# A change to a kernel

A Trainium2 kernel in Tile for eight cores. Each change is traced through the code before it is run; then its result is given, and at the end why.

## The inputs

From the reference program:

~~~python
D_MODEL = 1024
BATCH = 1
SEQ = 256
DEPTH = 2
CTX_LEN = 256
GRID_W = 64
N_MIXERS = 2
N_HEADS = 8
HEAD_DIM = 64
V_DIM = 2 * HEAD_DIM
QK_WIDTH = N_HEADS * 2 * HEAD_DIM
V_WIDTH = N_HEADS * V_DIM
ROPE_THETA = 10000.0
ROPE_PAIRS = HEAD_DIM // 4
N_FOURIER_GROUPS = 4
FOURIER_GROUP = D_MODEL // N_FOURIER_GROUPS
D_FF = 2816
N_MOD = 9
Q_BLOCK = 128
EPS = 1e-6
N_ATTN_LAYERS = (DEPTH + N_MIXERS - 1) // N_MIXERS
N_FOURIER_LAYERS = DEPTH // N_MIXERS
kernel_name = "hybrid_diffattn_fnet_macaron_dit_block"
_drawn_inputs = setup_float32
def setup_float32(seed: int = 0) -> dict:
    key = jax.random.key(0)
    ks = jax.random.split(key, 24)
    nrm = jax.random.normal
    f32 = jnp.float32
    NA, NF = N_ATTN_LAYERS, N_FOURIER_LAYERS
    return {
        "x": nrm(ks[0], (BATCH, SEQ, D_MODEL), f32),
        "c": nrm(ks[1], (BATCH, D_MODEL), f32),
        "ctx": nrm(ks[2], (BATCH, CTX_LEN, D_MODEL), f32),
        "c_ctx": nrm(ks[3], (D_MODEL,), f32),
        "norm_g": 1.0 + 0.05 * nrm(ks[4], (DEPTH, 3, D_MODEL), f32),
        "w_mod": 0.5 * nrm(ks[5], (DEPTH, D_MODEL, N_MOD * D_MODEL), f32) * D_MODEL ** -0.5,
        "b_mod": 0.01 * nrm(ks[6], (DEPTH, N_MOD * D_MODEL), f32),
        "ffn1_w_gu": nrm(ks[7], (DEPTH, D_MODEL, 2 * D_FF), f32) * D_MODEL ** -0.5,
        "ffn1_w_d": nrm(ks[8], (DEPTH, D_FF, D_MODEL), f32) * D_FF ** -0.5,
        "ffn2_w_gu": nrm(ks[9], (DEPTH, D_MODEL, 2 * D_FF), f32) * D_MODEL ** -0.5,
        "ffn2_w_d": nrm(ks[10], (DEPTH, D_FF, D_MODEL), f32) * D_FF ** -0.5,
        "attn_w_qkv": nrm(ks[11], (NA, D_MODEL, 2 * QK_WIDTH + V_WIDTH), f32) * D_MODEL ** -0.5,
        "attn_w_o": nrm(ks[12], (NA, V_WIDTH, D_MODEL), f32) * V_WIDTH ** -0.5,
        "attn_q_g": 1.0 + 0.05 * nrm(ks[13], (NA, HEAD_DIM), f32),
        "attn_k_g": 1.0 + 0.05 * nrm(ks[14], (NA, HEAD_DIM), f32),
        "attn_lam_q1": 0.1 * nrm(ks[15], (NA, HEAD_DIM), f32),
        "attn_lam_k1": 0.1 * nrm(ks[16], (NA, HEAD_DIM), f32),
        "attn_lam_q2": 0.1 * nrm(ks[17], (NA, HEAD_DIM), f32),
        "attn_lam_k2": 0.1 * nrm(ks[18], (NA, HEAD_DIM), f32),
        "attn_sub_g": 1.0 + 0.05 * nrm(ks[19], (NA, V_DIM), f32),
        "fourier_w": nrm(ks[20], (NF, D_MODEL, D_MODEL), f32) * D_MODEL ** -0.5,
    }
def setup_float32(seed=0):
    import zlib
    import numpy as np
    out = dict(_drawn_inputs(seed))
    spreads = {}
    factors = {'norm_g': 2.694,
     'b_mod': 3.318,
     'attn_q_g': 8.0,
     'attn_k_g': 8.0,
     'attn_lam_q1': 6.559,
     'attn_lam_k1': 8.0,
     'attn_lam_q2': 6.974,
     'attn_lam_k2': 8.0,
     'attn_sub_g': 4.837}
    for name, (base, spread) in spreads.items():
        noise = np.random.default_rng([zlib.crc32(name.encode()), seed]).standard_normal(out[name].shape)
        drawn = base * np.exp(spread * noise) if base else spread * noise
        out[name] = __import__('jax').numpy.asarray(drawn.astype(out[name].dtype))
    for name, factor in factors.items():
        out[name] = (out[name] * factor).astype(out[name].dtype)
    return out
def setup_inputs():
    return {k: jnp.asarray(v).astype(jnp.bfloat16) for k, v in setup_float32(0).items()}
~~~

## The kernel

This version passes the check below. Parts that the changes do not touch are left out, as marked.

~~~python
import math
import numpy as np
import ml_dtypes
import concourse.bass as bass
from concourse import mybir
A8 = ("core_a", "core_b", "hbm")
ALU = mybir.AluOpType
AF = mybir.ActivationFunctionType
AX = mybir.AxisListType
F32, F16, BF, I32 = mybir.dt.float32, mybir.dt.float16, mybir.dt.bfloat16, mybir.dt.int32
GRP = [list(range(8))]
FF = 352
MT = ((0, 128), (128, 128), (256, 96))
def input_shard_spec():
    return {
        "c": (None, A8),
        "c_ctx": (A8,),
        "w_mod": (None, A8, None),
        "ffn1_w_d": (None, A8, None),
        "ffn2_w_d": (None, A8, None),
        "attn_w_o": (None, A8, None),
        "fourier_w": (None, None, A8),
    }
def _consts():
    n = np.arange(256)
    ang = 2 * np.pi * np.outer(n, n) / 256
    C = (np.cos(ang) / 16).reshape(2, 128, 256).transpose(1, 0, 2).reshape(128, 512)
    S = (np.sin(ang) / 16).reshape(2, 128, 256).transpose(1, 0, 2).reshape(128, 512)
# ... lines 29 to 37 left out
    cols = np.tile(np.arange(64, dtype=np.float32), 4)
# ... lines 39 to 41 left out
    ct = np.zeros((128, 256), np.float32)
    st = np.zeros((128, 256), np.float32)
    for p in range(128):
        ax, hh, i = (p // 32) % 2, (p // 16) % 2, p % 16
        ct[p] = cos[:, ax, i]
        st[p] = sin[:, ax, i] * (-1.0 if hh == 0 else 1.0)
    kf = np.concatenate([ct, st], axis=1).astype(np.float32)
    return k16, kbf, kf
def kernel(tc, ins, outs):
    nc = tc.nc
    V, S, P, T, Y = nc.vector, nc.scalar, nc.gpsimd, nc.tensor, nc.sync
    ET = mybir.EngineType
    NOSYNC = mybir.DependencyInfo(mybir.DependencyClass.NoSync, mybir.DependencyReason.DATA)
    SYNC = mybir.DependencyInfo(mybir.DependencyClass.Sync, mybir.DependencyReason.DATA)
# ... lines 56 to 58 left out
    with tc.sbuf_pool(name="sb", bufs=1) as sb, tc.sbuf_pool(name="wk", bufs=2) as wk, tc.psum_pool(name="ps", bufs=1) as ps, tc.manual_schedule(engines={ET.PE, ET.Activation, ET.DVE, ET.SP, ET.Pool}):
        def bank(tag, bufs, dt=F32):
            return ps.tile([128, 512] if dt == F32 else [128, 1024], dt, tag=tag, bufs=bufs, name=tag)
        def gu_bank(dt=F32):
            return bank("gu", 3, dt)
        def dn_bank(dt=F32):
            return bank("dn", 3, dt)
        def sm_bank(dt=F32):
            return bank("sm", 2, dt)
        MW = {"m0": 32, "m1": 64, "m2": 24, "m3": 72}
        order = "m0 m1 p0 p1 h0 p0 h1 p1 h0 h1 m2 p0 p1 h0 h1 m3 p0 h0 p1 h1 p0 h0 s0 p1 h1 s1 f h0 h1 q0 q1 o0 o1".split()
        loads = []
        last = {}
        paced = [0]
        def ld(out, in_, after=None):
            i = Y.dma_start(out=out, in_=in_)
            if paced[0]:
                tc.add_manual_dep(i.ins, loads[-paced[0]].ins.name, SYNC, reason="pace")
            if after is not None:
                tc.add_manual_dep(i.ins, after.ins.name, SYNC, reason="pace")
            loads.append(i)
            return i
        craw = sb.tile([128, 2], BF, name="craw")
        doh = nc.inline_tensor(np.repeat(np.eye(8, dtype=np.float32), 128, axis=0), name="doh")
        dsel = nc.inline_tensor(np.tile(np.eye(16), (8, 1)).astype(np.float16), name="dsel")
        wm0 = sb.tile([128, 9216], BF, tag="wm", name="wm0")
        k16 = sb.tile([128, 1792], F16, name="k16s")
        kbf = sb.tile([128, 512], BF, name="kbfs")
        kfl = sb.tile([128, 512], F32, name="kfls")
        id16, perm16 = k16[:, 0:128], k16[:, 128:256]
        idbf, blk64, on1024, on128 = kbf[:, 0:128], kbf[:, 128:256], kbf[:, 256:384], kbf[:, 384:512]
        xt = [wk.tile([128, 1024], BF, tag="rv", bufs=4, name=f"xt{g}") for g in range(4)]
        xo = sb.tile([64, 1024], BF, name="xo")
        bm = sb.tile([72, 2, 128], BF, name="bm")
        ng = sb.tile([48, 128], BF, name="ng")
        tok = [ins["ctx"][0][0:128, :], ins["ctx"][0][128:256, :], ins["x"][0][0:128, :], ins["x"][0][128:256, :]]
        wgu, wd = {}, {}
        def ld_gu(l, f, parts=1):
            w = sb.tile([128, 8, 2, FF], BF, name=f"wgu{l}{f}")
            wgu[l, f] = w
            n = 8 // parts
            out = []
            for j in range(2):
                src = ins[f"ffn{f}_w_gu"][l][:, bass.ds(pid * FF + j * 2816, FF)].rearrange("(k p) f -> p k f", p=128)
                for q in range(parts):
                    out.append(lambda o=w[:, q * n:(q + 1) * n, j, :], s=src[:, q * n:(q + 1) * n, :], **kw: ld(o, s, **kw))
            return out
        def ld_d(l, f, **kw):
            w = sb.tile([128, 3, 1024], BF, name=f"wd{l}{f}")
            ld(w[:, 0:2, :], ins[f"ffn{f}_w_d"][l][0:256, :].rearrange("(k p) f -> p k f", p=128), **kw)
            ld(w[0:96, 2, :], ins[f"ffn{f}_w_d"][l][256:352, :])
            wd[l, f] = w
        S.dma_start(out=craw[:, 0:1], in_=ins["c"][0].rearrange("(p o) -> p o", o=1))
        S.dma_start(out=craw[:, 1:2], in_=ins["c_ctx"].rearrange("(p o) -> p o", o=1))
# ... lines 113 to 121 left out
        eps = sb.tile([128, 1], F32, name="eps")
        V.memset(eps[:], 1e-6)
        mhalf = sb.tile([128, 1], F32, name="mhalf")
        V.memset(mhalf[:], -0.5)
        epsr = sb.tile([1, 128], F32, name="epsr")
        V.memset(epsr[:], 1e-6)
        ones1 = sb.tile([1, 128], F32, name="ones1")
        V.memset(ones1[:], 1.0)
        wz = sb.tile([128, 128], F16, name="wz")
        V.memset(wz[:], 0.0)
        def warm(n, tile=None):
            tile = sm_bank() if tile is None else tile
            for _ in range(n):
                T.matmul(tile[:, 0:128], lhsT=wz[:], rhs=wz[:], start=True, stop=True)
        def rsqrt(out, v, w, name):
            t = wk.tile([128, w], F32, tag=f"rs_t{w}", name=name + "t")
            u = wk.tile([128, w], F32, tag=f"rs_u{w}", name=name + "u")
# ... lines 139 to 150 left out
            V.scalar_tensor_tensor(out, u[:], 1.5, out, ALU.add, ALU.mult)
        def run(*gens):
            gens = list(gens)
            while gens:
                for g in list(gens):
                    if next(g, StopIteration) is StopIteration:
                        gens.remove(g)
        def late(g, n):
            for _ in range(n):
                yield
            yield from g
        opened = []
        def out_tile(kind):
            c = kind[0]
            if c == "p":
                return wk.tile([128, 8, 128], F16, tag="rv", bufs=4, name="rv")
            if c == "h":
                return wk.tile([128, 8, 8, 16], F16, tag="hall", bufs=4, name="hall")
            if c == "m":
                return sb.tile([128, 8, MW[kind]], F32, name="mr" + kind)
            if c == "s":
                return wk.tile([128, 1], F32, tag="rft", name="rft")
            if c == "q":
                return wk.tile([128, 1024], F16, tag="rv", bufs=4, name="rq")
            if c == "f":
                return sb.tile([128, 8, 2, 16], F16, name="fr")
            return wk.tile([128, 1024], BF, tag="xr", name="oall")
        def view(kind, t):
            if kind[0] == "h":
                return t[:].rearrange("p r a t -> p r (a t)")
            if kind[0] == "f":
                return t[:].rearrange("p a h t -> p a (h t)")
            return t[:]
        def open_next():
            if not order or opened:
                return
            kind = order.pop(0)
            t = out_tile(kind)
            o = view(kind, t)
            cm = tc.collective(replica_groups=GRP, shared_outs=[o], sems=1, stream=kind)
            opened.append((kind, t, o, cm, cm.__enter__()))
        def exchange(kind, in_):
            open_next()
            k2, t, o, cm, cc = opened.pop()
            assert k2 == kind, (k2, kind)
            c = kind[0]
            pat = dict(rearrange="R p S f -> S p R f") if c in "pf" else dict(rearrange="R (S t) f -> S (R t) f") if c == "q" else dict(repeat="R p f -> S (R p) f" if c in "os" else "R p f -> S p R f")
            inc = cc.remote_dma_broadcast_einops(o, in_, remote_sem=cc.sems[0], **pat)
            cc.wait_inc(cc.sems[0], inc, acquire=[o])
            cm.__exit__(None, None, None)
            open_next()
            return t
        wms = [wm0]
        cs = sb.tile([128, 2], F16, name="cs")
        S.activation(cs[:], craw[:], AF.Silu)
        cop = {}
        cz = sb.tile([128, 32], F16, name="cz")
        P.memset(cz[:], 0.0)
        S.copy(cz[:, 0:1], cs[:, 0:1])
        def mods_partial(l, b0, b1, nv, name, stream):
            n = b1 - b0
            pm = sm_bank()
            for b in range(b0, b1):
                T.matmul(pm[:, (b - b0) * nv:(b - b0 + 1) * nv], lhsT=wms[l][:, b * 128:(b + 1) * 128], rhs=cs[:, 0:nv], start=True, stop=True)
            mine = sb.tile([128, n * nv], F32, name=name + "p")
            cop[name] = V.tensor_copy(mine[:], pm[:, 0:n * nv])
            return exchange(stream, mine[:])
        def mods_tail(l, n, n1):
            pm = gu_bank()
            mine = sb.tile([128, n], F32, name="m1p")
            for b in range(n):
                T.matmul(pm[:, b:b + 32], lhsT=wms[l][:, b * 128:(b + 1) * 128], rhs=cz[:], start=True, stop=True)
                if b == n1:
                    yield
            yield
            V.tensor_copy(mine[:], pm[:, 0:n])
            yield exchange("m3", mine[:])
        bt = sb.tile([128, 2, 72], F32, name="bt")
        gt = sb.tile([128, 2, 3, 8], F32, name="gt")
        md = {(0, 0): sb.tile([128, 9, 8], F32, name="md00"), (0, 1): sb.tile([128, 9, 8], F32, name="md01"), (1, 0): sb.tile([128, 9, 8], F32, name="md10")}
        md16 = {}
        coef = {}
        def mods_finish(l, every, b0, b1, nv):
            n = b1 - b0
            tot = sb.tile([128, n * nv], F32, name=f"mt{l}{b0}")
            last["tot"] = V.tensor_reduce(tot[:], every[:].rearrange("p r f -> p f r"), AX.X, ALU.add)
            for v in reversed(range(nv)):
                V.tensor_tensor(md[l, v][:].rearrange("p k a -> p (k a)")[:, b0:b1], tot[:].rearrange("p (n v) -> p n v", v=nv)[:, :, v], bt[:, l, b0:b1], ALU.add)
        def mod_ab(l, v, j):
            a = sb.tile([128, 8], F32, name=f"ca{l}{v}{j}")
            V.scalar_tensor_tensor(a[:], md[l, v][:, 3 * j + 1, :], 1.0, gt[:, l, j, :], ALU.add, ALU.mult)
            coef[l, v, j] = (a, md[l, v][:, 3 * j, :])
        def mod_b16(l, j, vs):
            W = 32 if len(vs) == 1 else 2
            t = sb.tile([128, 8, W], F16, name=f"sh{l}{j}")
            if W > 2:
                P.memset(t[:], 0.0)
            for i, v in enumerate(vs):
                V.tensor_scalar(t[:, :, i], md[l, v][:, 3 * j, :], 16.0 if (l, j) == (1, 1) else 1.0, None, ALU.mult)
            md16[l, j] = t
        def mod_gate(l, v, j):
            if j == 1:
                coef[l, v, "g", j] = md[l, v][:, 5, :]
            else:
                g = sb.tile([128, 8], F32, name=f"cg{l}{v}{j}")
                V.tensor_scalar(g[:], md[l, v][:, 3 * j + 2, :], 8.0 if (l, j) == (0, 0) else 0.5, None, ALU.mult)
                coef[l, v, "g", j] = g[:]
        ss = [sb.tile([128, 1], F32, name=f"ss{g}") for g in range(4)]
        r0 = [sb.tile([128, 1], F32, name=f"r0{g}") for g in range(4)]
        xT = {}
        def stat(g, eng):
            junk = wk.tile([128, 1024], F16, tag="junk", name="junk")
            if eng is S:
                S.activation(junk[:], xt[g][:], AF.Square, scale=1 / 32, accum_out=ss[g][:])
            else:
                V.scalar_tensor_tensor(junk[:], xt[g][:], 1 / 1024, xt[g][:], ALU.mult, ALU.mult, accum_out=ss[g][:])
            if g == 0:
                V.tensor_scalar(ss[g][:], ss[g][:], 1e-6, None, ALU.add)
                run(rsqrt(r0[g][:], ss[g][:], 1, "r0n"))
            else:
                P.tensor_scalar(ss[g][:], ss[g][:], 1e-6, None, ALU.add)
                P.tensor_tensor(r0[g][:], ss[g][:], mhalf[:], ALU.pow)
        def xnorm_v(g):
            xr = wk.tile([128, 1024], F16, tag="xr", name="xr")
            V.tensor_scalar(xr[:], xt[g][:], r0[g][:], None, ALU.mult)
            return xr
        xrs = {}
        def xnorm(g, split=False):
            xr = xrs.pop(g) if g in xrs else xnorm_v(g)
            pxs = [dn_bank(F16), dn_bank(F16)] if split else [dn_bank(F16)] * 2
            for a in range(8):
                T.transpose(pxs[a // 4][:, a * 128:(a + 1) * 128], xr[:, a * 128:(a + 1) * 128], id16)
            xT[g] = pxs
        h0 = [wk.tile([128, 8, 8, 16], F16, tag="hall", bufs=4, name=f"h0{g}").rearrange("p r a t -> p (r a t)").rearrange("p (a q) -> p a q", a=8) for g in range(4)]
        def h0_evac(g, eng):
            a_, b_ = coef[0, 1 if g < 2 else 0, 0]
            for a in KO:
                src = xT[g][a // 4][:, a * 128:(a + 1) * 128]
                if eng is V or (eng is None and a < 4):
                    V.tensor_scalar(h0[g][:, a, :], src, a_[:, a:a + 1], b_[:, a:a + 1], ALU.mult, ALU.add)
                else:
                    S.activation(h0[g][:, a, :], src, AF.Identity, bias=b_[:, a:a + 1], scale=a_[:, a:a + 1])
        KO = (0, 4, 1, 5, 2, 6, 3, 7)
# ... lines 294 to 315 left out
        wq = sb.tile([128, 8, 3, 128], BF, name="wq")
# ... lines 317 to 329 left out
        qkg = sb.tile([128, 2], BF, name="qkg")
        sg = sb.tile([128, 1], BF, name="sg")
        lamv = sb.tile([1, 4, 64], BF, name="lamv")
        wo = sb.tile([128, 1024], BF, name="wo")
        gu11, gu12 = [], []
        def late_loads(after):
            Y.dma_start(out=sel[:], in_=dsel[:, :])
            Y.dma_start(out=oh[:], in_=doh[bass.ds(pid * 128, 128), :])
            paced[0] = 3
            for k, i in enumerate(ld_gu(0, 2, 2)):
                i(**(dict(after=after) if k == 0 else {}))
            wm1 = sb.tile([128, 9216], BF, tag="wm", name="wm1")
            wms.append(wm1)
            for j in range(6):
                ld(wm1[:, j * 1536:(j + 1) * 1536], ins["w_mod"][1][:, j * 1536:(j + 1) * 1536])
            ld(k16[:, 256:1792], d16[:, 256:1792])
            ld(wf[:], ins["fourier_w"][0].rearrange("(g k p) f -> p g k f", g=4, p=128))
            ld_d(0, 2)
            gu11.extend(ld_gu(1, 1, 2))
            paced[0] = 2
        def loads_3():
            gu11[0](after=last["sl"])
            gu11[1]()
            gu11[2]()
            gu11[3]()
            ld_d(1, 1)
            gu12.extend(ld_gu(1, 2, 2))
        def loads_4():
            gu12[0](after=last["sl"])
            paced[0] = 3
            gu12[1]()
            gu12[2]()
            gu12[3]()
        def loads_5():
            ld_d(1, 2, after=last["sl"])
        wf = sb.tile([128, 4, 2, 128], BF, name="wf")
        oh = sb.tile([128, 8], F32, name="oh")
        sel = sb.tile([128, 16], F16, name="sel")
        own5 = sb.tile([128, 1], F32, name="own5")
# ... lines 369 to 376 left out
        def tick(n=1):
            for _ in range(n):
                if bg and next(bg[0], StopIteration) is StopIteration:
                    bg.pop(0)
        def flush():
            while bg:
                tick()
        def gu_mm(mi, rhs, l, f, mid=None):
            m0, mw = MT[mi]
            pg = gu_bank()
            for j in range(2):
                for i, k in enumerate(KO):
                    T.matmul(pg[0:mw, j * 128:(j + 1) * 128], lhsT=wgu[l, f][:, k, j, m0:m0 + mw], rhs=rhs(k), start=(i == 0), stop=(i == 7))
                if j == 0 and mid is not None:
                    mid()
            return pg
        def gu_vec(act, mi, pg, bias=None):
            mw = MT[mi][1]
            sl = wk.tile([128, 128], F32, tag="sl", bufs=3, name="sl")
            if bias is None:
                S.activation(sl[0:mw, :], pg[0:mw, 0:128], AF.Silu)
                V.scalar_tensor_tensor(act[0:mw, mi, :], pg[0:mw, 128:256], 0.0625, sl[0:mw, :], ALU.mult, ALU.mult)
            else:
                last["sl"] = S.activation(sl[0:mw, :], pg[0:mw, 0:128], AF.Silu, bias=bias[0:mw, mi:mi + 1])
                V.scalar_tensor_tensor(act[0:mw, mi, :], pg[0:mw, 128:256], bias[0:mw, 3 + mi:4 + mi], sl[0:mw, :], ALU.add, ALU.mult)
        def ffn_gu(rhs, l, f, between=()):
            act = wk.tile([128, 3, 128], F16, tag="act", bufs=3, name="act")
            between = list(between)
            for mi in range(3):
                gu_vec(act, mi, gu_mm(mi, rhs, l, f))
                if between:
                    b = between.pop(0)
                    if b is not None:
                        b()
            return act
        def ffn_bias2(l, f, j, mk):
            pm = mk()
            for jj in range(2):
                for mi, (m0, mw) in enumerate(MT):
                    c = jj * 3 + mi
                    for k in range(8):
                        T.matmul(pm[0:mw, c * 32:c * 32 + 32], lhsT=wgu[l, f][:, k, jj, m0:m0 + mw], rhs=md16[l, j][:, k, :], start=(k == 0), stop=(k == 7))
            yield
            t = sb.tile([128, 6], F32, name=f"gb{l}{f}")
            for c0, c1, mw in ((0, 2, 128), (2, 3, 96), (3, 5, 128), (5, 6, 96)):
                V.tensor_scalar(t[0:mw, c0:c1], pm[0:mw, c0 * 32:c1 * 32:32], 1.0, None, ALU.mult)
            yield t
        def ffn_bias(l, f, j, mk):
            b = ffn_bias2(l, f, j, mk)
            next(b)
            return next(b)
        def down(act, w, kts, gate, stream, mid=None, mk=None):
            part = wk.tile([128, 8, 8, 16], F16, tag="part", bufs=3, name="part")
            pds = [(mk or dn_bank)(), (mk or dn_bank)()]
            n = len(kts)
            early = [(h, i) for h in range(2) for i in range(n - 1)]
# ... lines 433 to 439 left out
            for a in range(4):
                S.activation(part[:, :, a, :], pds[0][:, a * 128:(a + 1) * 128].rearrange("p (s t) -> p s t", s=8), AF.Identity, scale=gate[:, a:a + 1])
            V.tensor_tensor(part[:].rearrange("p s a t -> p a s t")[:, 4:8], pds[1][:].rearrange("p (a s t) -> p a s t", a=4, s=8), gate[:, 4:8, None, None].to_broadcast([128, 4, 8, 16]), ALU.mult)
            return exchange("p" + stream, part[:].rearrange("p s a t -> p s (a t)"))
        def ffn_down(act, l, f, gate, stream, mid=None):
            return down(lambda mi, mw: act[0:mw, mi, :], lambda mi, mw, a: wd[l, f][0:mw, mi, a * 128:(a + 1) * 128], [(i, m[1]) for i, m in enumerate(MT)], gate, stream, mid)
        def resid_sum(rv, xr):
            psu = sm_bank()
            for r in range(8):
                T.matmul(psu[:, 0:128], lhsT=id16, rhs=rv[:, r, :], start=(r == 0), stop=(r == 7))
            return V.tensor_tensor(xr[:].rearrange("p a t -> p (a t)"), xr[:].rearrange("p a t -> p (a t)"), psu[:, 0:128], ALU.add)
        st = ("0", "1")
        acts = [None] * 4
        hA = [None] * 4
        def normA(g):
            a_, b_ = coef[0, 1 if g < 2 else 0, 1]
            resid_sum(rvs[g], xres[g])
            sq = wk.tile([128, 8, 16], BF, tag="sq", bufs=3, name="sq")
            S.activation(sq[:], xres[g][:], AF.Square)
            xa = wk.tile([128, 8, 16], F32, tag="xaf", name="xaf")
            V.tensor_tensor(xa[:], xres[g][:], a_[:, :, None].to_broadcast([128, 8, 16]), ALU.mult)
            yield
            pm = sm_bank()
            for a in range(8):
                T.matmul(pm[:, 0:16], lhsT=on1024, rhs=sq[:, a, :], start=(a == 0), stop=(a == 7))
            rr = wk.tile([128, 16], F32, tag="rr", bufs=3, name="rr")
            S.activation(rr[:], pm[:, 0:16], AF.Ln, bias=eps[:])
            S.activation(rr[:], rr[:], AF.Exp, scale=-0.5)
            V.tensor_tensor(xa[:], xa[:], rr[:, None, :].to_broadcast([128, 8, 16]), ALU.mult)
            xs = wk.tile([128, 8, 16], F16, tag="xa", bufs=3, name="xs")
            last["xs"] = V.tensor_tensor(xs[:], xa[:], b_[:, :, None].to_broadcast([128, 8, 16]), ALU.add)
            hA[g] = exchange("h" + st[g % 2], xs[:].rearrange("p a t -> p (a t)"))
        rvs = [None] * 4
        xres = []
        def own_rows():
            po = sm_bank(BF)
            for a in range(8):
                T.transpose(po[:, a * 64:(a + 1) * 64], xo[:, a * 128:(a + 1) * 128], idbf[0:64, 0:64])
            for g in range(4):
                t = sb.tile([128, 8, 16], F32, name=f"xres{g}")
                V.tensor_copy(t[:], po[:, 0:512].rearrange("p (a q) -> p a q", a=8)[:, :, g * 16:(g + 1) * 16])
                xres.append(t)
        mm = {}
        def m01_send():
            mm["01"] = mods_partial(0, 16, 48, 2, "m01", "m1")
        gf = sb.tile([128, 2, 2], F32, name="gf")
        qkg16 = sb.tile([128, 2], F16, name="qkg16")
        def qk_gains():
            V.tensor_copy(qkg16[:], qkg[:])
            pgx = sm_bank()
            T.matmul(pgx[:, 0:2], lhsT=id16, rhs=qkg16[:], start=True, stop=True)
            T.matmul(pgx[:, 2:4], lhsT=perm16, rhs=qkg16[:], start=True, stop=True)
            V.tensor_copy(gf[:].rearrange("p s j -> p (s j)"), pgx[:, 0:4])
            V.tensor_scalar(gf[:, :, 0], gf[:, :, 0], 0.125, None, ALU.mult)
        lp = sb.tile([1, 2, 64], F32, name="lp")
        ls = sb.tile([1, 2], F32, name="ls")
        le = sb.tile([1, 2], F32, name="le")
        nl = sb.tile([1, 1], F32, name="nl")
        sgs = sb.tile([128, 1], F32, name="sgs")
        def lam_1():
            V.tensor_tensor(lp[:], lamv[:, 0::2, :], lamv[:, 1::2, :], ALU.mult)
            V.tensor_reduce(ls[:], lp[:], AX.X, ALU.add)
            V.tensor_scalar(sgs[:], sg[:], 0.8, None, ALU.mult)
        stat(2, S)
        acts[0] = ffn_gu(lambda k: h0[0][:, k, :], 0, 1, between=(None, lambda: xrs.update({2: xnorm_v(2)})))
        stat(3, S)
        acts[1] = ffn_gu(lambda k: h0[1][:, k, :], 0, 1, between=(lambda: (xnorm(2), h0_evac(2, V)), lambda: (m01_send(), loads_2(cop["m01"]), xrs.update({3: xnorm_v(3)})), lambda: xnorm(3)))
        acts[2] = ffn_gu(lambda k: h0[2][:, k, :], 0, 1, between=(lambda: h0_evac(3, V), None, own_rows))
        mods_finish(0, mm["01"], 16, 48, 2)
        for v in (1, 0):
            mod_gate(0, v, 0)
            mod_ab(0, v, 1)
        mod_gate(0, 0, 1)
        rvs[0] = ffn_down(acts[0], 0, 1, coef[0, 1, "g", 0], st[0])
        acts[3] = ffn_gu(lambda k: h0[3][:, k, :], 0, 1, between=(qk_gains, lam_1))
        S.preload_act_table_set("natural_log_exp_and_others")
        S.activation(le[:], ls[:], AF.Exp)
        ctab = sb.tile([128, 2, 2, 256], F32, name="ctab")
        for s in range(2):
            for j in range(2):
                V.tensor_scalar(ctab[:, s, j, :], kfl[:, s * 256:(s + 1) * 256], gf[:, s, j:j + 1], None, ALU.mult)
        rvs[1] = ffn_down(acts[1], 0, 1, coef[0, 1, "g", 0], st[1])
        V.scalar_tensor_tensor(nl[:], le[:, 1:2], -0.2, le[:, 0:1], ALU.add, ALU.subtract)
        na = [normA(g) for g in range(4)]
        next(na[0])
        rvs[2] = ffn_down(acts[2], 0, 1, coef[0, 0, "g", 0], st[0], lambda: run(na[0]))
        next(na[1])
        rvs[3] = ffn_down(acts[3], 0, 1, coef[0, 0, "g", 0], st[1], lambda: run(na[1]))
        gb = {}
        qk = sb.tile([128, 2, 256], F16, name="qk")
        kc = sb.tile([128, 256], F16, name="kc")
        vtok = sb.tile([128, 4, 128], F16, name="vtok")
        def proj(g):
            pk = dn_bank()
            js = (1, 2) if g < 2 else (0, 1, 2)
            for j in js:
                for k in range(8):
                    T.matmul(pk[:, j * 128:(j + 1) * 128], lhsT=wq[:, k, j, :], rhs=hA[g][:, :, k, :], start=(k == 0), stop=(k == 7))
            return pk
        def qkv(g, pk):
            n0 = 1 if g < 2 else 0
            nn = 2 - n0
            t0 = (g % 2) * 128
            W = nn * 128
            r16 = wk.tile([128, 2, 128], F16, tag="r16", name="r16")
            sq = wk.tile([128, 2, 128], BF, tag="hsq", name="hsq")
            S.activation(sq[:, n0:2, :], pk[:, n0 * 128:256].rearrange("p (j t) -> p j t", t=128), AF.Square)
            V.tensor_copy(r16[:, n0:2, :], pk[:, n0 * 128:256].rearrange("p (j t) -> p j t", t=128))
            vT = wk.tile([128, 128], F16, tag="vT", name="vT")
            S.copy(vT[:], pk[:, 256:384])
            yield
            if g >= 2:
                psw = gu_bank()
                T.matmul(psw[:, 0:256], lhsT=perm16, rhs=r16[:].rearrange("p j t -> p (j t)"), start=True, stop=True)
            pm = sm_bank()
            T.matmul(pm[:, 0:W], lhsT=blk64, rhs=sq[:, n0:2, :].rearrange("p j t -> p (j t)"), start=True, stop=True)
            yield
            r = wk.tile([128, 2, 128], F32, tag="hr", name="hr")
            rf = r[:, n0:2, :].rearrange("p j t -> p (j t)")
            S.activation(rf, pm[:, 0:W], AF.Ln, bias=eps[:])
            S.activation(rf, rf, AF.Exp, scale=-0.5)
            if g >= 2:
                warm(12)
                m1 = wk.tile([128, 2, 128], F32, tag="m1", name="m1")
                m2 = wk.tile([128, 2, 128], F32, tag="m2", name="m2")
                V.tensor_tensor(m1[:], r16[:], ctab[:, 0, :, t0:t0 + 128], ALU.mult)
                V.tensor_tensor(m2[:], psw[:, 0:256].rearrange("p (j t) -> p j t", j=2), ctab[:, 1, :, t0:t0 + 128], ALU.mult)
                V.tensor_tensor(m1[:], m1[:], m2[:], ALU.add)
                V.tensor_tensor(qk[:, :, t0:t0 + 128], m1[:], r[:], ALU.mult)
            else:
                V.scalar_tensor_tensor(kc[:, t0:t0 + 128], r16[:, 1, :], gf[:, 0, 1:2], r[:, 1, :], ALU.mult, ALU.mult)
            yield
            pv = sm_bank(F16)
            T.transpose(pv[:, 0:128], vT[:], id16)
            S.copy(vtok[:, g, :], pv[:, 0:128])
        pq = sb.tile([128, 8, 2, 128], F16, name="pq")
        def fold(s, mk):
            pps = []
            for mt in range(2):
                pp = mk()
                pps.append(pp)
                for kt in range(2):
                    o = 256 + s * 512 + kt * 256 + mt * 128
                    T.matmul(pp[:].rearrange("p (g f) -> p g f", g=4), lhsT=k16[:, o:o + 128], rhs=wf[:, :, kt, :], start=(kt == 0), stop=(kt == 1))
            yield
            V.tensor_copy(pq[:, 0::2, s, :], pps[0][:].rearrange("p (g f) -> p g f", g=4))
            S.copy(pq[:, 1::2, s, :], pps[1][:].rearrange("p (g f) -> p g f", g=4))
        pks = [proj(0)]
        next(na[2])
        run(na[2])
        pks.append(proj(1))
        next(na[3])
        run(na[3])
        late_loads(last["xs"])
        pks.append(proj(2))
        m02 = mods_partial(0, 48, 72, 1, "m02", "m2")
        q0, q1, q2 = [qkv(g, pks[g]) for g in range(3)]
        next(q0)
        next(q1)
        run(q0, q1)
        next(q2)
        next(q2)
        pks.append(proj(3))
        run(q2, late(qkv(3, pks[3]), 0))
        mods_finish(0, m02, 48, 72, 1)
        mod_ab(0, 0, 2)
        mod_gate(0, 0, 2)
        mod_b16(0, 2, (0,))
        pnl = sm_bank()
        T.matmul(pnl[:, 0:1], lhsT=ones1[:], rhs=nl[:], start=True, stop=True)
        nlam = sb.tile([128, 1], F32, name="nlam")
        V.tensor_copy(nlam[:], pnl[:, 0:1])
        es, dg = {}, {}
        def scores(qb, c):
            pS = dn_bank() if (qb, c) == (1, 1) else gu_bank()
            q_ = qk[c * 64:(c + 1) * 64, 0, qb * 128:(qb + 1) * 128]
            T.matmul(pS[:, 0:256], lhsT=q_, rhs=kc[c * 64:(c + 1) * 64, :], start=True, stop=True)
            T.matmul(pS[:, 256:512], lhsT=q_, rhs=qk[c * 64:(c + 1) * 64, 1, :], start=True, stop=True)
            nm = wk.tile([128, 1], F32, tag="nm", bufs=4, name="nm")
            V.tensor_reduce(nm[:], pS[:], AX.X, ALU.max, negate=True)
            yield
            e = wk.tile([128, 512], F16, tag="e", bufs=4, name="e")
            z = wk.tile([128, 1], F32, tag="z", bufs=4, name="z")
            S.activation(e[:], pS[:], AF.Exp, bias=nm[:], accum_out=z[:])
            yield
            yield
            r = wk.tile([128, 1], F32, tag="rz", bufs=4, name="rz")
            V.reciprocal(r[:], z[:])
            d = wk.tile([128, 128], F16, tag="dg", bufs=4, name="dg")
            if c == 0:
                V.tensor_scalar(d[:], id16, r[:], None, ALU.mult)
            else:
                V.tensor_scalar(d[:], id16, r[:], nlam[:], ALU.mult, ALU.mult)
            es[qb, c], dg[qb, c] = e, d
        on, pTs, aTs, pOs, ros = {}, {}, {}, {}, {}
        def att_t(qb):
            pT = [sm_bank(), sm_bank()] if qb == 0 else [dn_bank(), dn_bank()]
            for c in range(2):
                for kb in range(4):
                    T.matmul(pT[kb // 2][:, (kb % 2) * 128:(kb % 2 + 1) * 128], lhsT=es[qb, c][:, kb * 128:(kb + 1) * 128], rhs=dg[qb, c][:], start=(c == 0 and kb % 2 == 0), stop=(c == 1 and kb % 2 == 1))
            aT = wk.tile([128, 512], F16, tag="aT", name="aT")
            S.copy(aT[:, 0:256], pT[0][:, 0:256])
            V.tensor_copy(aT[:, 256:512], pT[1][:, 0:256])
            aTs[qb] = aT
        def att_pv(qb):
            pO = gu_bank()
            for kb in range(4):
                T.matmul(pO[:, 0:128], lhsT=vtok[:, kb, :], rhs=aTs[qb][:, kb * 128:(kb + 1) * 128], start=(kb == 0), stop=(kb == 3))
            osq = wk.tile([128, 128], BF, tag="osq", name="osq")
            S.activation(osq[:], pO[:, 0:128], AF.Square)
            pOs[qb] = pO, osq
        def att_rms(qb):
            pm = sm_bank()
            T.matmul(pm[:, 0:128], lhsT=on128, rhs=pOs[qb][1][:], start=True, stop=True)
            ro = wk.tile([128, 128], F32, tag="ro", name="ro")
            S.activation(ro[:], pm[:, 0:128], AF.Ln, bias=eps[:])
            S.activation(ro[:], ro[:], AF.Exp, scale=-0.5)
            t = wk.tile([128, 128], F16, tag="on", name="on")
            V.scalar_tensor_tensor(t[:], pOs[qb][0][:, 0:128], sgs[:], ro[:], ALU.mult, ALU.mult)
            on[qb] = t
        def att_out(qb, mk):
            rvs[2 + qb] = down(lambda mi, mw: on[qb][:], lambda mi, mw, a: wo[:, a * 128:(a + 1) * 128], [(0, 128)], coef[0, 0, "g", 1], st[qb], mk=mk)
        run(scores(0, 0), late(scores(0, 1), 0), late(scores(1, 0), 1), late(scores(1, 1), 1))
        gb[0, 2] = ffn_bias(0, 2, 2, dn_bank)
        warm(6, gu_bank())
        att_t(0)
        att_t(1)
# ... lines 667 to 669 left out
        att_rms(1)
        warm(10, gu_bank())
        att_out(0, dn_bank)
        att_out(1, gu_bank)
        S.preload_act_table(AF.Silu)
        m1g = mods_tail(1, 72, 48)
        next(m1g)
        run(fold(0, sm_bank))
        def none():
            pass
        RC = 0.4464307894023197
        def rms_mm(pm, sq):
            T.matmul(pm, lhsT=epsr[:], rhs=ones1[:, 0:16], start=True, stop=False)
            for a in range(8):
                T.matmul(pm, lhsT=on1024, rhs=sq[:, a, :], start=False, stop=(a == 7))
        def rsqrt2(out, v, w):
            t = wk.tile([128, w], F32, tag=f"rs_t{w}", name="rt_")[0:out.shape[0], :]
            V.tensor_scalar(out.bitcast(I32), v.bitcast(I32), -0.5, 1596981248.0, ALU.mult, ALU.add)
            yield
            V.tensor_tensor(t, out, out, ALU.mult)
            yield
            V.tensor_tensor(t, t, v, ALU.mult)
            yield
            V.scalar_tensor_tensor(t, t, -3.1110840511271336, t, ALU.add, ALU.mult)
            yield
            V.scalar_tensor_tensor(out, t, 4.351175813981286, out, ALU.add, ALU.mult)
            yield
        rF = {}
        def normf(g):
            resid_sum(rvs[g], xres[g])
            xs = wk.tile([128, 8, 16], F16, tag="xa", bufs=3, name="xs")
            V.tensor_tensor(xs[:], xres[g][:], coef[1, 0, 1][0][:, :, None].to_broadcast([128, 8, 16]), ALU.mult)
            hA[g] = exchange("h" + st[g % 2], xs[:].rearrange("p a t -> p (a t)"))
            sq = wk.tile([128, 8, 16], BF, tag="sq", bufs=3, name="sq")
            S.activation(sq[:], xres[g][:], AF.Square)
            yield
            pm = sm_bank()
            T.matmul(pm[0:16, 0:1], lhsT=epsr[:, 0:16], rhs=ones1[:, 0:1], start=True, stop=False)
            for a in range(8):
                T.matmul(pm[0:16, 0:1], lhsT=sq[:, a, :], rhs=on1024[:, 0:1], start=False, stop=(a == 7))
            yield
            rr = wk.tile([128, 1], F32, tag="rrf", name="rrf")
            yield from rsqrt2(rr[0:16, :], pm[0:16, 0:1], 1)
            rF[g] = exchange("s" + st[g % 2], rr[0:16, :])
        def norm(g, j, l):
            resid_sum(rvs[g], xres[g])
            sq = wk.tile([128, 8, 16], BF, tag="sq", bufs=3, name="sq")
            S.activation(sq[:], xres[g][:], AF.Square)
            xa = wk.tile([128, 8, 16], F32, tag="xaf", name="xaf")
            V.tensor_tensor(xa[:], xres[g][:], coef[l, 0, j][0][:, :, None].to_broadcast([128, 8, 16]), ALU.mult)
            yield
            pm = sm_bank()
            rms_mm(pm[:, 0:16], sq)
            yield
            rr = wk.tile([128, 16], F32, tag="rr", bufs=3, name="rr")
            yield from rsqrt2(rr[:], pm[:, 0:16], 16)
            xs = wk.tile([128, 8, 16], F16, tag="xa", bufs=3, name="xs")
            add = (l, j) == (1, 0)
            V.scalar_tensor_tensor(xa[:] if add else xs[:], xa[:], RC, rr[:, None, :].to_broadcast([128, 8, 16]), ALU.mult, ALU.mult)
            if add:
                V.tensor_tensor(xs[:], xa[:], coef[l, 0, j][1][:, :, None].to_broadcast([128, 8, 16]), ALU.add)
            hA[g] = exchange("h" + st[g % 2], xs[:].rearrange("p a t -> p (a t)"))
        def steps(g, n=99):
            for _ in range(n):
                if next(g, StopIteration) is StopIteration:
                    break
        def ffn_layer(l, f, gate, bias, gen3=None, gen2=None, a0=none, a2=none, amid=none, b0=none, b2=none, post=none, dn=None, late2=False):
            act = [wk.tile([128, 3, 128], F16, tag="act", bufs=3, name="act") for _ in range(2)]
            def tile_of(i, mi, mid=None, end=none):
                h = hA[2 + i]
                pg = gu_mm(mi, lambda k: h[:, :, k, :], l, f, mid)
                end()
                gu_vec(act[i], mi, pg, bias)
            e3, e2 = gen3 or iter(()), gen2 or iter(())
            dn = dn or ffn_down
# ... lines 745 to 762 left out
        wdg = sb.tile([128, 3, 1024], F16, name="wdg")
        gbc = []
        g16 = sb.tile([128, 8], F16, name="g16")
        def gate_rows():
            V.tensor_copy(g16[:], coef[1, 0, "g", 2])
            gbc.append(wk.tile([128, 1024], F16, tag="part", bufs=3, name="gbc"))
            for h in range(2):
                pg = gu_bank()
                for q in range(4):
                    a = h * 4 + q
                    T.matmul(pg[:, q * 128:(q + 1) * 128], lhsT=g16[:, a:a + 1].to_broadcast([128, 128]), rhs=id16, start=(q == 0), stop=(q == 3))
                S.copy(gbc[0][:, h * 512:(h + 1) * 512], pg[:])
        def gate_fold(k):
            mw = MT[k][1]
            V.tensor_tensor(wdg[0:mw, k, :], wd[1, 2][0:mw, k, :], gbc[0][0:mw, :], ALU.mult)
        def down_tok(act, l, f, gate, stream, mid=None):
            part = wk.tile([128, 1024], F16, tag="part", bufs=3, name="part")
            pds = [dn_bank(), dn_bank()]
            for h, mi in ((0, 0), (0, 1), (1, 0), (1, 1), (0, 2), (1, 2)):
                mw = MT[mi][1]
                T.matmul(pds[h][:], lhsT=act[0:mw, mi, :], rhs=wdg[0:mw, mi, h * 512:(h + 1) * 512], start=(mi == 0), stop=(mi == 2))
            V.tensor_copy(part[:, 0:512], pds[0][:])
            S.copy(part[:, 512:1024], pds[1][:])
            return exchange("q" + stream, part[:])
        xhl = [sb.tile([128, 2, 8, 16], BF, name=f"xhl{i}") for i in range(2)]
        def x_split(i):
            V.tensor_copy(xhl[i][:, 0], xres[2 + i][:])
            V.tensor_tensor(xhl[i][:, 1], xres[2 + i][:], xhl[i][:, 0], ALU.subtract)
        def x_tok(i):
            ps_ = [sm_bank(), sm_bank()] if i == 0 else [gu_bank(), gu_bank()]
            for h in range(2):
                for q in range(4):
                    for s in range(2):
                        T.matmul(ps_[h][0:16, q * 128:(q + 1) * 128], lhsT=xhl[i][:, s, h * 4 + q, :], rhs=idbf, start=(q == 0 and s == 0), stop=False)
            return ps_
        psx = {}
        stores = []
        def final(i):
            for h in range(2):
                T.matmul(psx[i][h][0:16, :], lhsT=sel[:], rhs=rvs[2 + i][:, h * 512:(h + 1) * 512], start=False, stop=True)
            ot = wk.tile([16, 1024], BF, tag="junk", name="ot")
            lc = V.tensor_copy(ot[:, 0:512], psx[i][0][0:16, :])
            S.copy(ot[:, 512:1024], psx[i][1][0:16, :])
            oall = exchange("o" + st[i], ot[:])
            stores.append(oall)
            if i == 1:
                for k, t in enumerate(stores):
                    o = Y.dma_start(out=outs[0][0][k * 128:(k + 1) * 128, :], in_=t[:])
                    if k == 0:
                        tc.add_manual_dep(o.ins, lc.ins.name, SYNC, reason="after the last partials")
        e2 = norm(2, 2, 0)
        steps(e2, 1)
        next(m1g)
        steps(e2, 1)
        e3 = norm(3, 2, 0)
        steps(e2)
        warm(12, gu_bank())
        steps(e3, 1)
        warm(6, gu_bank())
        steps(e3)
        mm["1"] = next(m1g)
        gb[1, 1] = sb.tile([128, 6], F32, name="gb11")
        P.memset(gb[1, 1][:], 0.0)
        def mods1_fin():
            mods_finish(1, mm["1"], 0, 72, 1)
            mod_ab(1, 0, 0)
        def mods1_rest():
            warm(12, gu_bank())
            mod_gate(1, 0, 0)
            for j in (1, 2):
                mod_ab(1, 0, j)
                mod_gate(1, 0, j)
                mod_b16(1, j, (0,))
            oj = sb.tile([128, 8], F32, name="oj")
            V.tensor_tensor(oj[:], oh[:], coef[1, 0, "g", 1], ALU.mult)
            V.tensor_reduce(own5[:], oj[:], AX.X, ALU.add)
        ffn_layer(0, 2, coef[0, 0, "g", 2], gb[0, 2], gen2=norm(2, 0, 1), a0=loads_3, b0=mods1_fin, post=mods1_rest, late2=True)
        ffn_layer(1, 1, coef[1, 0, "g", 0], gb[1, 1], gen3=norm(3, 0, 1), gen2=normf(2), a0=loads_4, a2=lambda: run(fold(1, gu_bank)), b0=loads_5)
        pf = dn_bank()
        def four_proj(g):
            hc = wk.tile([128, 8, 128], F16, tag="xr", name="hc")
            hv = hA[g][:].rearrange("p r a t -> p a r t")
            V.tensor_copy(hc[:, 0:6, :].rearrange("p a (r t) -> p a r t", r=8), hv[:, 0:6])
            S.copy(hc[:, 6:8, :].rearrange("p a (r t) -> p a r t", r=8), hv[:, 6:8])
            ph = dn_bank()
            for n_, k in enumerate((0, 1, 6, 2, 3, 7, 4, 5)):
                T.matmul(ph[:, 0:256], lhsT=hc[:, k, :], rhs=pq[:, k, :, :].rearrange("p s f -> p (s f)"), start=(n_ == 0), stop=(n_ == 7))
            return ph
        def four_tok(g, ph):
            i = g - 2
            t = wk.tile([128, 256], F16, tag="hp", name="hp")
            V.tensor_scalar(t[:], ph[:, 0:256], rF[g][:], RC, ALU.mult, ALU.mult)
            for s in range(2):
                o = 256 + (0 if s == 0 else 1024) + i * 256
                T.matmul(pf[:, 0:256], lhsT=t[:, s * 128:(s + 1) * 128], rhs=k16[:, o:o + 256], start=(i == 0 and s == 0), stop=(i == 1 and s == 1))
            if i == 0:
                for k in range(8):
                    T.matmul(pf[:, 0:1], lhsT=pq[:, k, 0, :], rhs=md16[1, 1][:, k, 0:1], start=False, stop=False)
        e3 = normf(3)
        warm(16, gu_bank())
        ph = four_proj(2)
        steps(e3, 2)
        four_tok(2, ph)
        steps(e3)
        warm(10, gu_bank())
        ph = four_proj(3)
        gate_rows()
        four_tok(3, ph)
        fo = sb.tile([128, 8, 2, 16], F16, name="fo")
# ... lines 872 to 877 left out
        pm = gu_bank()
        rr = wk.tile([128, 32], F32, tag="rr2", name="rr2")
        xaf, xsq = [], []
        for g in (2, 3):
            V.tensor_tensor(xres[g][:], xres[g][:], fr[:, :, g - 2, :], ALU.add)
            sq = wk.tile([128, 8, 16], BF, tag="sq", bufs=3, name="sq")
# ... lines 884 to 886 left out
        for g in (2, 3):
            for a in range(8):
                T.matmul(pm[:, (g - 2) * 16:(g - 1) * 16], lhsT=on1024, rhs=xsq[g - 2][:, a, :], start=False, stop=(a == 7 and g == 3))
            xa = wk.tile([128, 8, 16], F32, tag="xaf", name="xaf")
# ... lines 891 to 896 left out
        for g in (2, 3):
            xs = wk.tile([128, 8, 16], F16, tag="xa", bufs=3, name="xs")
            V.scalar_tensor_tensor(xs[:], xaf[g - 2][:], RC, rr[:, None, (g - 2) * 16:(g - 1) * 16].to_broadcast([128, 8, 16]), ALU.mult, ALU.mult)
            hA[g] = exchange("h" + st[g % 2], xs[:].rearrange("p a t -> p (a t)"))
        gb[1, 2] = next(gb12)
# ... lines 902 to 909 left out
~~~

## The check

Each version is built for the chip and then run in the instruction-level simulator with its race detector on. The run must end, and the outputs must be finite and agree with the reference within bounds. A version can fail by a data race, a semaphore race, a deadlock, NaN or inf, wrong values, a read of memory that it has not written, or a refusal by the build. The simulator fills memory that was never written with NaN and refuses most reads of bytes that still belong to an earlier tile. Tile gives a tile its slot at its first write; tiles of one tag take their slots in the order in which the code first writes them, while other ready work may be reordered; a deadlock over slots is found when the kernel is built. The race detector takes semaphore waits and drains, with what follows from them, as order. Queue order serves between TensorE's matmuls and transposes, except in the row-tile case below; on another engine it does not order a compute instruction's write after an earlier compute instruction's read, whatever the distance. It also counts as data races, when nothing orders them, two engines on one PSUM bank and 32-partition quadrant, reads included; two matmuls from different row tiles of one tiling mode into one bank and quadrant; and two Pool instructions in which different Q7 cores both read or both write the same 16 partitions, the cores being counted from each operand's start partition. A wait on an engine's compute instruction covers its earlier compute instructions. Most reads of SBUF or PSUM bytes last written under another tensor's name are refused, padding included.

## Change 1, to the kernel above

~~~diff
--- before.py
+++ after.py
@@ -66,7 +66,7 @@
         def sm_bank(dt=F32):
             return bank("sm", 2, dt)
         MW = {"m0": 32, "m1": 64, "m2": 24, "m3": 72}
-        order = "m0 m1 p0 p1 h0 p0 h1 p1 h0 h1 m2 p0 p1 h0 h1 m3 p0 h0 p1 h1 p0 h0 s0 p1 h1 s1 f h0 h1 q0 q1 o0 o1".split()
+        order = "m0 m1 p0 p1 m2 h0 h1 p0 p1 h0 h1 p0 p1 h0 h1 m3 p0 h0 p1 h1 p0 h0 s0 p1 h1 s1 f h0 h1 q0 q1 o0 o1".split()
         loads = []
         last = {}
         paced = [0]
@@ -451,6 +451,23 @@
         st = ("0", "1")
         acts = [None] * 4
         hA = [None] * 4
+        RC = 0.4464307894023197
+        def rms_mm(pm, sq):
+            T.matmul(pm, lhsT=epsr[:], rhs=ones1[:, 0:16], start=True, stop=False)
+            for a in range(8):
+                T.matmul(pm, lhsT=on1024, rhs=sq[:, a, :], start=False, stop=(a == 7))
+        def rsqrt2(out, v, w):
+            t = wk.tile([128, w], F32, tag=f"rs_t{w}", name="rt_")[0:out.shape[0], :]
+            V.tensor_scalar(out.bitcast(I32), v.bitcast(I32), -0.5, 1596981248.0, ALU.mult, ALU.add)
+            yield
+            V.tensor_tensor(t, out, out, ALU.mult)
+            yield
+            V.tensor_tensor(t, t, v, ALU.mult)
+            yield
+            V.scalar_tensor_tensor(t, t, -3.1110840511271336, t, ALU.add, ALU.mult)
+            yield
+            V.scalar_tensor_tensor(out, t, 4.351175813981286, out, ALU.add, ALU.mult)
+            yield
         def normA(g):
             a_, b_ = coef[0, 1 if g < 2 else 0, 1]
             resid_sum(rvs[g], xres[g])
@@ -460,12 +477,17 @@
             V.tensor_tensor(xa[:], xres[g][:], a_[:, :, None].to_broadcast([128, 8, 16]), ALU.mult)
             yield
             pm = sm_bank()
-            for a in range(8):
-                T.matmul(pm[:, 0:16], lhsT=on1024, rhs=sq[:, a, :], start=(a == 0), stop=(a == 7))
             rr = wk.tile([128, 16], F32, tag="rr", bufs=3, name="rr")
-            S.activation(rr[:], pm[:, 0:16], AF.Ln, bias=eps[:])
-            S.activation(rr[:], rr[:], AF.Exp, scale=-0.5)
-            V.tensor_tensor(xa[:], xa[:], rr[:, None, :].to_broadcast([128, 8, 16]), ALU.mult)
+            if g < 2:
+                rms_mm(pm[:, 0:16], sq)
+                yield from rsqrt2(rr[:], pm[:, 0:16], 16)
+                V.scalar_tensor_tensor(xa[:], xa[:], RC, rr[:, None, :].to_broadcast([128, 8, 16]), ALU.mult, ALU.mult)
+            else:
+                for a in range(8):
+                    T.matmul(pm[:, 0:16], lhsT=on1024, rhs=sq[:, a, :], start=(a == 0), stop=(a == 7))
+                S.activation(rr[:], pm[:, 0:16], AF.Ln, bias=eps[:])
+                S.activation(rr[:], rr[:], AF.Exp, scale=-0.5)
+                V.tensor_tensor(xa[:], xa[:], rr[:, None, :].to_broadcast([128, 8, 16]), ALU.mult)
             xs = wk.tile([128, 8, 16], F16, tag="xa", bufs=3, name="xs")
             last["xs"] = V.tensor_tensor(xs[:], xa[:], b_[:, :, None].to_broadcast([128, 8, 16]), ALU.add)
             hA[g] = exchange("h" + st[g % 2], xs[:].rearrange("p a t -> p (a t)"))
@@ -510,22 +532,21 @@
             mod_gate(0, v, 0)
             mod_ab(0, v, 1)
         mod_gate(0, 0, 1)
+        na = [normA(g) for g in range(4)]
+        gb = {}
         rvs[0] = ffn_down(acts[0], 0, 1, coef[0, 1, "g", 0], st[0])
-        acts[3] = ffn_gu(lambda k: h0[3][:, k, :], 0, 1, between=(qk_gains, lam_1))
+        rvs[1] = ffn_down(acts[1], 0, 1, coef[0, 1, "g", 0], st[1])
+        acts[3] = ffn_gu(lambda k: h0[3][:, k, :], 0, 1, between=(lambda: mm.update({"02": mods_partial(0, 48, 72, 1, "m02", "m2")}), lambda: (next(na[0]), qk_gains()), lambda: (run(na[0]), lam_1())))
+        next(na[1])
         S.preload_act_table_set("natural_log_exp_and_others")
         S.activation(le[:], ls[:], AF.Exp)
+        rvs[2] = ffn_down(acts[2], 0, 1, coef[0, 0, "g", 0], st[0], lambda: run(na[1]))
+        rvs[3] = ffn_down(acts[3], 0, 1, coef[0, 0, "g", 0], st[1])
         ctab = sb.tile([128, 2, 2, 256], F32, name="ctab")
         for s in range(2):
             for j in range(2):
                 V.tensor_scalar(ctab[:, s, j, :], kfl[:, s * 256:(s + 1) * 256], gf[:, s, j:j + 1], None, ALU.mult)
-        rvs[1] = ffn_down(acts[1], 0, 1, coef[0, 1, "g", 0], st[1])
         V.scalar_tensor_tensor(nl[:], le[:, 1:2], -0.2, le[:, 0:1], ALU.add, ALU.subtract)
-        na = [normA(g) for g in range(4)]
-        next(na[0])
-        rvs[2] = ffn_down(acts[2], 0, 1, coef[0, 0, "g", 0], st[0], lambda: run(na[0]))
-        next(na[1])
-        rvs[3] = ffn_down(acts[3], 0, 1, coef[0, 0, "g", 0], st[1], lambda: run(na[1]))
-        gb = {}
         qk = sb.tile([128, 2, 256], F16, name="qk")
         kc = sb.tile([128, 256], F16, name="kc")
         vtok = sb.tile([128, 4, 128], F16, name="vtok")
@@ -541,11 +562,11 @@
             nn = 2 - n0
             t0 = (g % 2) * 128
             W = nn * 128
-            r16 = wk.tile([128, 2, 128], F16, tag="r16", name="r16")
-            sq = wk.tile([128, 2, 128], BF, tag="hsq", name="hsq")
+            r16 = wk.tile([128, 2, 128], F16, tag="r16", bufs=3, name="r16")
+            sq = wk.tile([128, 2, 128], BF, tag="hsq", bufs=3, name="hsq")
             S.activation(sq[:, n0:2, :], pk[:, n0 * 128:256].rearrange("p (j t) -> p j t", t=128), AF.Square)
             V.tensor_copy(r16[:, n0:2, :], pk[:, n0 * 128:256].rearrange("p (j t) -> p j t", t=128))
-            vT = wk.tile([128, 128], F16, tag="vT", name="vT")
+            vT = wk.tile([128, 128], F16, tag="vT", bufs=3, name="vT")
             S.copy(vT[:], pk[:, 256:384])
             yield
             if g >= 2:
@@ -559,7 +580,8 @@
             S.activation(rf, pm[:, 0:W], AF.Ln, bias=eps[:])
             S.activation(rf, rf, AF.Exp, scale=-0.5)
             if g >= 2:
-                warm(12)
+                if g == 3:
+                    warm(8)
                 m1 = wk.tile([128, 2, 128], F32, tag="m1", name="m1")
                 m2 = wk.tile([128, 2, 128], F32, tag="m2", name="m2")
                 V.tensor_tensor(m1[:], r16[:], ctab[:, 0, :, t0:t0 + 128], ALU.mult)
@@ -591,20 +613,25 @@
         next(na[3])
         run(na[3])
         late_loads(last["xs"])
+        q0, q1 = [qkv(g, pks[g]) for g in range(2)]
+        next(q0)
+        next(q1)
         pks.append(proj(2))
-        m02 = mods_partial(0, 48, 72, 1, "m02", "m2")
-        q0, q1, q2 = [qkv(g, pks[g]) for g in range(3)]
+        q2 = qkv(2, pks[2])
+        next(q2)
         next(q0)
         next(q1)
         run(q0, q1)
         next(q2)
+        pks.append(proj(3))
         next(q2)
-        pks.append(proj(3))
-        run(q2, late(qkv(3, pks[3]), 0))
-        mods_finish(0, m02, 48, 72, 1)
+        q3 = qkv(3, pks[3])
+        next(q3)
+        mods_finish(0, mm["02"], 48, 72, 1)
         mod_ab(0, 0, 2)
         mod_gate(0, 0, 2)
         mod_b16(0, 2, (0,))
+        run(q3, q2)
         pnl = sm_bank()
         T.matmul(pnl[:, 0:1], lhsT=ones1[:], rhs=nl[:], start=True, stop=True)
         nlam = sb.tile([128, 1], F32, name="nlam")
@@ -674,26 +701,8 @@
         S.preload_act_table(AF.Silu)
         m1g = mods_tail(1, 72, 48)
         next(m1g)
-        run(fold(0, sm_bank))
         def none():
             pass
-        RC = 0.4464307894023197
-        def rms_mm(pm, sq):
-            T.matmul(pm, lhsT=epsr[:], rhs=ones1[:, 0:16], start=True, stop=False)
-            for a in range(8):
-                T.matmul(pm, lhsT=on1024, rhs=sq[:, a, :], start=False, stop=(a == 7))
-        def rsqrt2(out, v, w):
-            t = wk.tile([128, w], F32, tag=f"rs_t{w}", name="rt_")[0:out.shape[0], :]
-            V.tensor_scalar(out.bitcast(I32), v.bitcast(I32), -0.5, 1596981248.0, ALU.mult, ALU.add)
-            yield
-            V.tensor_tensor(t, out, out, ALU.mult)
-            yield
-            V.tensor_tensor(t, t, v, ALU.mult)
-            yield
-            V.scalar_tensor_tensor(t, t, -3.1110840511271336, t, ALU.add, ALU.mult)
-            yield
-            V.scalar_tensor_tensor(out, t, 4.351175813981286, out, ALU.add, ALU.mult)
-            yield
         rF = {}
         def normf(g):
             resid_sum(rvs[g], xres[g])
@@ -816,10 +825,12 @@
         steps(e2, 1)
         e3 = norm(3, 2, 0)
         steps(e2)
-        warm(12, gu_bank())
+        f0 = fold(0, dn_bank)
+        next(f0)
         steps(e3, 1)
         warm(6, gu_bank())
         steps(e3)
+        run(f0)
         mm["1"] = next(m1g)
         gb[1, 1] = sb.tile([128, 6], F32, name="gb11")
         P.memset(gb[1, 1][:], 0.0)
~~~

### Trace

1. The hunks in order.
 - `order`: m2 moves to just after the first `p0 p1`, and the following h/p kinds are permuted.
 - `RC`, `rms_mm`, `rsqrt2` move up, text unchanged. They use `epsr`, `ones1`, `on1024` and tag rs_t16.
 - `normA`: groups 0 and 1 use `rms_mm` + `rsqrt2` (one sm bank, `rr`, `rs_t16`). Groups 2 and 3 keep Ln/Exp.
 - FFN1 section: `na` and `gb` are created earlier. Down 1 moves before `acts[3]`. m2, `next(na[0])` and `run(na[0])` go in as `between` calls, na[1] is the `mid` of down 2, and ctab comes after the downs.
 - `qkv`: tags r16, hsq, vT go from 2 to 3 slots. `warm` becomes 8 matmuls, only for g=3.
 - The q0..q3 schedule is reordered; `mods_finish(0, mm["02"], ...)` now comes before `run(q3, q2)`.
 - `fold(0, sm_bank)` is removed and becomes `f0 = fold(0, dn_bank)`, split around e3. One `warm(12, gu_bank())` goes.

2. Does every `exchange` meet its `assert k2 == kind`? m0, then `m01_send` m1. Down 0 gives p0, down 1 gives p1. In `acts[3]`, after mi=0 comes m2; after mi=1 `next(na[0])` stops at its first yield, before its exchange; after mi=2 `run(na[0])` gives h0. `next(na[1])` sends nothing. Down 2 has `lambda: run(na[1])` as mid. The spot where `down` calls mid is left out, but the old order "h0 p0 h1 p1", with `run(na[0])` and `run(na[1])` as mids, passes only if mid precedes the exchange, so h1 then p0. Down 3 gives p1; na[2] and na[3] give h0 and h1; attention gives p0 and p1; e2 and e3 give h0 and h1; the third `next(m1g)` gives m3. The new string reads m0 m1 p0 p1 m2 h0 h1 p0 p1 h0 h1 p0 p1 h0 h1 m3, an exact match. The tail is unaltered.

3. Do opened receive tiles take slots that are still needed? Tag hall, 4 slots: `h0[0..3]` come first. The first receive tile opens after m2 and replaces `h0[0]`, read by `acts[0]`, done. The next opens after h0 and replaces `h0[1]`, read by `acts[1]`. The third opens after down 3's p1 and replaces `h0[2]`; the fourth replaces `h0[3]`, whose last reader `acts[3]` was written before the downs. Tag rv, 4 slots: p0, p1, p0, p1 replace xt[0..3]. xt[2] and xt[3] were last read by `xnorm_v(2)` and `xnorm_v(3)`, called inside `acts[0]` and `acts[1]`. Attention's p0 replaces rvs[0], read by na[0]. No opening waits on an instruction that comes after it.

4. m2 runs much earlier; are `wms[0][:, 6144:9216]` written by then? The loads of wm0 are in left-out lines, some likely in loads_2. `late_loads`, the printed loader between the new and old places of m2, writes only wm1, k16, wf, FFN weights, sel and oh. No wm0 load shows between the two places, and loads_2 is called inside `acts[1]`, before. As for the slot, `wm1` shares tag wm with one buffer; the last reader of wm0 now precedes `late_loads`, where before it followed. That is an easier wait, not a new one.

5. Inputs of na[0] at its first `next`: `rvs[0]` is set by down 0; `xres` is filled by `own_rows` as the third between of `acts[2]`; `coef[0, 1, 1]` by `mod_ab(0, v, 1)` just above. All are in place. For na[1], `rvs[1]` exists since down 1 moved ahead.

6. New arithmetic in `normA`. `rms_mm(pm[:, 0:16], sq)` starts with a K=1 fp32 matmul of `epsr` and `ones1` (both memset near the top) with start=True, then eight bf16 matmuls with start=False into the same columns: one accumulation group, eps added once, so dropping `bias=eps[:]` loses nothing. `rsqrt2` reads one PSUM input per Vector instruction: `v.bitcast(I32)` in the first, `v` as in1 in the third. The Vector limit of one PSUM tensor input in the Trainium skill's "PSUM — Partial Sum Buffer" is kept. `t` is sliced `[0:128]` and written by `out*out` before it is read. The result is scaled by RC exactly as in `norm`, which pairs the same constants. Then `xa*RC*rr` and `+ b_`: the same expression as the Ln/Exp form, to the accuracy already used for `norm`.

7. Slots in `normA`: sq 3, xaf 2, rr 3, xa 3. na[1] begins only after na[0] has ended; na[2] and na[3] are also one after another. The fourth xs waits for the h0 send of the first, earlier in the code.
 sm banks inside `acts[3]`: m2's pm is copied to `mine` before the next sm tile matters; resid_sum's psu is read by the `tensor_tensor`; qk_gains' pgx is read by `tensor_copy` into gf; na[0]'s pm is read in rsqrt2 step three. Each reader is emitted before the second-next sm tile's first write.

8. Act tiles, 3 slots: `acts[3]` replaces `acts[0]`, read by down 0 ahead of it. dn banks, 3: down 0 and down 1 take two each, evacuated into part before the next request needs them. Part, 3 slots: the fourth waits on down 0's send.
 `lam_1` now runs as the third between, after `run(na[0])`; `ls` is written there and read by `S.activation(le[:], ls[:], AF.Exp)` after `acts[3]`. `gf` is written by qk_gains after mi=1 and first read by ctab. ctab's first reader is qkv(2), stage 3. All are in order. Silu, Square and Identity precede the log/exp preload; na[0] and na[1] need neither Ln nor Exp.

9. The qkv walk.
 - Stage 1 of q0 and q1 takes r16/hsq/vT slots 1 and 2; after proj(2), q2 takes slot 3. With 2 slots, q2's vT would wait on q0's transpose, later in PE order; `bufs=3` removes that.
 - proj(0..2) use three dn banks. proj(3) needs proj(0)'s, all of whose readers (sq, r16, vT) are in q0 stage 1, much earlier.
 - sm: pm0, pm1; `run(q0, q1)` emits Ln of both, then pv0 and pv1. pm2 then follows pv0's copy.
 - `next(q2)` stage 3 emits Ln on pm2, the m1 product from r16 and the m2 product from psw.
 - `run(q3, q2)`: trip 1 is q3 stage 2 (pm3, psw), then q2 stage 4 (pv2, replacing pm2, already read) and q2 ends. Trip 2: q3 stage 3 emits Ln on pm3 before `warm(8)` takes an sm tile, so pm3 can be released. The last trip is pv3.
 - hr, 2 slots: q2 follows q0, q3 follows q1, both ended. m1 and m2 serve q2 and q3 only.
 No wait points forward.

10. `mods_finish(0, mm["02"], 48, 72, 1)`: width 24×1, MW m2 = 24. It fills md rows 6 to 8, which `mod_ab(0, 0, 2)` and `mod_gate(0, 0, 2)` read. `md16[0, 2]` is ready before `ffn_bias(0, 2, 2, dn_bank)`. The Pool memset and Vector write to that tile are ordered by tile tracking.

11. fold(0): does holding two dn banks across e3 block anything? Between `next(f0)` and `run(f0)`, e3 uses sm banks and `warm` uses gu. No dn request arises, and attention's dn tiles were read into part before. k16 and wf come from `late_loads`. Each pp has a bank of its own; Vector reads pps[0], Scalar pps[1], so no shared bank. `pq` is written before `fold(1)` and `four_proj`. mods_tail's gu bank stays open across one warm fewer than before.

12. Space: r16 +512, hsq +512, vT +256 bytes per partition. Small, and the full total cannot be formed from the printed lines.

13. Weighing. Nothing found reads unwritten bytes, waits on a later instruction or breaks the exchange order. The riskiest new access is m2's read of the last third of wm0 inside `acts[3]`; it closes because `late_loads`, the printed loader skipped over, writes no wm0. Next is q2's early stage 1, closed by the three-slot tags. What remains is unseen code in `down` and loads_2. The forecast is a pass.

Verdict before the run: it passes the check (chance of passing: 85 in 100).

### Result

The version passed the check.

## Why change 1 passed

A near version deadlocked:

~~~text
concourse.bass_interp.DeadlockException: Deadlock detected!
Tile sm_1176 (needed by I-1177, InstMatmult from kernel.py::595) is waiting for a slot of tag 'sm' (without tag= or offset=, a tile's tag is its name) of pool 'ps' (bufs=2); all of that tag's slots are held by sm_1164, sm_1166.
Tile r16_1158 (needed by I-1161, InstTensorCopy from kernel.py::568) is waiting for a slot of tag 'r16' (without tag= or offset=, a tile's tag is its name) of pool 'wk' (bufs=2); all of that tag's slots are held by r16_1121, r16_1127.
If the tiles on a line above must be live at the same time, raise bufs= for their tag or give some of them another tag.
[cut]
~~~

From that version to this one:

~~~diff
--- before.py
+++ after.py
@@ -563,9 +563,9 @@
             t0 = (g % 2) * 128
             W = nn * 128
-            r16 = wk.tile([128, 2, 128], F16, tag="r16", name="r16")
-            sq = wk.tile([128, 2, 128], BF, tag="hsq", name="hsq")
+            r16 = wk.tile([128, 2, 128], F16, tag="r16", bufs=3, name="r16")
+            sq = wk.tile([128, 2, 128], BF, tag="hsq", bufs=3, name="hsq")
             S.activation(sq[:, n0:2, :], pk[:, n0 * 128:256].rearrange("p (j t) -> p j t", t=128), AF.Square)
             V.tensor_copy(r16[:, n0:2, :], pk[:, n0 * 128:256].rearrange("p (j t) -> p j t", t=128))
-            vT = wk.tile([128, 128], F16, tag="vT", name="vT")
+            vT = wk.tile([128, 128], F16, tag="vT", bufs=3, name="vT")
             S.copy(vT[:], pk[:, 256:384])
             yield
~~~

The place most easily broken is the new order `next(q0)`, `next(q1)`, `next(q2)`: three groups have run their first stage before q0 or q1 has read its buffers for the last time. A tag with two slots must then serve three live tiles, and `bufs=3` on tags r16, hsq and vT keeps it right.

The near version lacks that. Its message says `r16_1158`, wanted by the tensor copy `I-1161`, waits while `r16_1121` and `r16_1127` hold both slots; these are q2's tile against those of q0 and q1. The numbers agree: a first stage makes six tiles and instructions (1121 to 1127), and one more first stage plus the bank and 24 matmuls of `proj(2)` lead to 1158. The holder q0 is last read by the Vector instruction that writes `kc`, written after q2's copy on the same engine, whose order `tc.manual_schedule` keeps. Each waits for the other.

The sm line is the same shortage met on the Scalar engine. By the same count `I-1177` is the transpose of q0's vT, and `sm_1164` and `sm_1166` are the pm tiles of q0 and q1, whose `AF.Ln` stands behind q2's `S.copy(vT[:], ...)`. That copy needs a vT slot, which only the transpose frees. The vT line is not in the printed part of the message.

The rule comes from the code and the check's text: a slot is taken at first write, in written order. The hsq increase is not needed by any printed line of the message.

On a chip. No chip run of this version is shown, and a pass in the simulator leaves that open.

The trace in hindsight. The forecast was right. Step 9 decided it: it walked q0 to q3 and named the third slot, though it gave only vT ("q2's vT would wait on q0's transpose") and missed the r16 cycle on Vector that the message prints.

Step 8 is false in "Silu, Square and Identity precede the log/exp preload": the downs for `rvs[2]` and `rvs[3]` stand after the preload and use `AF.Identity`, and qkv uses `AF.Square` after it.

Step 11 is false in "attention's dn tiles were read into part before": those of `att_t(1)` go to aT and the dn score tile to e. All are still read earlier.

Step 3 is false in saying that `acts[3]` "was written before the downs": in this version the downs for `rvs[0]` and `rvs[1]` stand ahead of it, and only those for `rvs[2]` and `rvs[3]` follow. The fourth hall tile opens later still, after na[2]'s h0, so the conclusion holds.

Step 2 inferred where left-out `down` calls its mid, and step 4 rested partly on unseen loads; the pass settles both for this version.

To carry over. When generators sharing a tag are advanced so that one more of them starts before the first ends, count the live tiles per tag and check whether the freeing read stands behind the new write, on the same engine's queue or, as with vT here, through other engines.
